# A change to a kernel

A Trainium2 kernel in raw Bass for eight cores. Each change is traced through the code before it is run; then its result is given, and at the end why.

## The inputs

From the reference program:

~~~python
D_MODEL = 2048
BATCH = 8
SEQ = 2048
DEPTH = 1
HEAD_DIM = 64
N_Q_HEADS = D_MODEL // HEAD_DIM
N_KV_HEADS = 4
GQA_GROUP = N_Q_HEADS // N_KV_HEADS
WINDOW = 128
GLA_HEADS = 4
GLA_DK = (D_MODEL // 2) // GLA_HEADS
GLA_DV = D_MODEL // GLA_HEADS
GLA_GATE_RANK = 16
GLA_GATE_NORMALIZER = 16.0
GLA_CHUNK = 64
FFN_HIDDEN = ((8 * D_MODEL // 3 + 255) // 256) * 256
RMS_EPS = 1e-6
MASK_VALUE = -1e30
IN_WIDTHS = (
    N_Q_HEADS * HEAD_DIM,
    N_KV_HEADS * HEAD_DIM,
    N_KV_HEADS * HEAD_DIM,
    GLA_HEADS * GLA_DK,
    GLA_HEADS * GLA_DK,
    GLA_HEADS * GLA_DV,
    GLA_GATE_RANK,
    GLA_HEADS * GLA_DV,
    D_MODEL,
    D_MODEL,
)
D_IN = sum(IN_WIDTHS)
kernel_name = "hybrid_swa_sink_gla_swiglu_block"
def setup_inputs(seed: int = 0) -> dict:
    key = jax.random.key(seed)
    ks = jax.random.split(key, 14)
    f32 = jnp.float32
    def normal(k, shape, scale):
        return jax.random.normal(k, shape, f32) * scale
    return {
        "x": jax.random.normal(ks[0], (BATCH, SEQ, D_MODEL), f32),
        "norm1_w": 1.0 + normal(ks[1], (DEPTH, D_MODEL), 0.02),
        "w_in": normal(ks[2], (DEPTH, D_MODEL, D_IN), D_MODEL ** -0.5),
        "gla_gate_w2": normal(ks[3], (DEPTH, GLA_GATE_RANK, GLA_HEADS * GLA_DK), GLA_GATE_RANK ** -0.5),
        "gla_gate_b": normal(ks[4], (DEPTH, GLA_HEADS * GLA_DK), 0.02),
        "attn_sinks": normal(ks[5], (DEPTH, N_Q_HEADS), 0.5),
        "gla_norm_w": 1.0 + normal(ks[6], (DEPTH, GLA_DV), 0.02),
        "w_out": normal(ks[7], (DEPTH, D_MODEL, D_MODEL), D_MODEL ** -0.5),
        "norm2_w": 1.0 + normal(ks[8], (DEPTH, D_MODEL), 0.02),
        "w_ffn_gate": normal(ks[9], (DEPTH, D_MODEL, FFN_HIDDEN), D_MODEL ** -0.5),
        "w_ffn_up": normal(ks[10], (DEPTH, D_MODEL, FFN_HIDDEN), D_MODEL ** -0.5),
        "w_ffn_down": normal(ks[11], (DEPTH, FFN_HIDDEN, D_MODEL), FFN_HIDDEN ** -0.5),
        "final_norm_w": 1.0 + normal(ks[12], (D_MODEL,), 0.02),
    }
~~~

## The kernel

This version passes the check below. Parts that the changes do not touch are left out, as marked.

~~~python
import numpy as np
import concourse.bass as bass
import concourse.mybir as mybir
from collections import deque
from concourse.bass_utils import run_bass_kernel_spmd
F32 = mybir.dt.float32
BF16 = mybir.dt.bfloat16
AF = mybir.ActivationFunctionType
ALU = mybir.AluOpType
AX = mybir.AxisListType
D = 2048
T = 2048
HT = 1024
NTL = HT // 128
KC = D // 128
FF = 5632
HC = FF // 128
DIN = 12816
O_AQ, O_AK, O_AV, O_GQ, O_GK, O_GV, O_GLR, O_GR, O_GA, O_GB = (
    0, 2048, 2304, 2560, 3584, 4608, 6656, 6672, 8720, 10768)
EPS = 1e-6
NEG = -30000.0
KB = 1024
CELLS = 8
PIECES = (8, 8, 7, 7, 7, 7)
POFF = (0, 8, 16, 23, 30, 37)
LAST = len(PIECES) - 1
FIRST = ([((O_AV, 256), (O_GLR, 16)), KC * 272], [((O_AK, 256),), KC * 256], [((O_AQ, 512),), KC * 512],
         [((O_GA, 512),), KC * 512])
class Signal:
    def __init__(self, nc, name, values, step=1):
        self.sem = nc.alloc_semaphore(name=name)
        self.name = name
        self.step = step
        self.n = 0
        self.values = values.setdefault(name, {})
        self.final = values["final"]
    def up(self, key):
        self.n += self.step
        assert not self.final or self.values[key] == self.n, (self.name, key)
        self.values[key] = self.n
        return self.sem, self.step
    def at(self, key):
        return self.values[key] if self.final else self.values.get(key, self.step)
class Queue:
    def __init__(self, engine):
        self.e = engine
        self.seen = {}
    def wait_ge(self, sig, key):
        v = sig.at(key)
        if self.seen.get(sig.name, 0) < v:
            self.e.wait_ge(sig.sem, v)
            self.seen[sig.name] = v
def sb(nc, name, off, shape, dt):
    n = 1
    for s in shape:
        n *= s
    flat = nc.alloc_sbuf_tensor_at(name, [128, n], dt, offset=off)[:, :]
    if len(shape) == 1:
        return flat
    if len(shape) == 2:
        return flat.rearrange("p (a b) -> p a b", a=shape[0])
    return flat.rearrange("p (a b c) -> p a b c", a=shape[0], b=shape[1])
NBIG, NUP, NDN = 30, HC, 4 * len(PIECES)
NHALF = NBIG + NUP + NDN
NLOADS = 2 * NHALF
def cells_of(i):
    half, n = divmod(i, NHALF)
    ring = 4 - 4 * half
    if n < NBIG:
        c = 2 * ((n + 2 * half) % 4)
        return c, c + 1
    if n < NBIG + NUP:
        return ring + (n - NBIG) % 4,
    return (ring + n - NBIG - NUP) % CELLS,
def turned_by_dma(h, t):
    return h < 3 or t < 4
def banks_of(u):
    return (0, 1, 2, 3) if u % 2 == 0 else (4, 5, 6, 7)
def make_plan():
    plan = []
    put = plan.append
# ... lines 83 to 85 left out
    def bank(pool, *freed):
        lst = pools[pool]
        b = lst[turn[pool] % len(lst)]
        turn[pool] += 1
        return b, hold(b, *freed)
    def hold(b, *freed):
        before, held[b] = held[b], freed
        return before
# ... lines 94 to 96 left out
    def load():
        i = count["load"]
        if i == NLOADS or any(cell_busy[c] for c in cells_of(i)):
            return False
        put(("load", i, sum([cell_freed[c] for c in cells_of(i)], ())))
        for c in cells_of(i):
            cell_busy[c] = True
        count["load"] = i + 1
        return True
    def take():
        i = count["take"]
        count["take"] = i + 1
        return i
    def done_with(i, key):
        free_cells(cells_of(i), key)
    def free_cells(cells, key):
        for c in cells:
            cell_busy[c], cell_freed[c] = False, (key,)
        while load():
            pass
    chain_q, side_q, par = deque(), deque(), []
    def step(q):
        while q:
            try:
                next(q[0])
                return
            except StopIteration:
                q.popleft()
    def step_all():
        for gen in list(par):
            try:
                next(gen)
            except StopIteration:
                par.remove(gen)
    def tick():
        step(chain_q)
        step(side_q)
        step_all()
    def drain_par():
        while par:
            step_all()
    def drain(q):
        while q:
            for _ in q.popleft():
                pass
    def spaced(gen):
        for _ in gen:
            yield
            yield
    def sleep(n):
        for _ in range(n):
            yield
    def turned(norm, half, t, qs):
        for q in qs:
            b, prev = bank("s", ("d_nm", ("x", norm, half, t, q)))
            put(("turn", norm, half, t, q, b, prev))
    def norm1_tile(t):
        put(("n1_sq", 0, t))
        yield
        put(("n1_sc", 0, t))
        yield
        turned(1, 0, t, range(2))
        yield
    def norm1_next():
        yield from sleep(24)
        ready = ()
        for tiles, after in (((0,), (2,)), ((1,), (3,)), ((2,), (4,)), ((3,), (5,)), ((4, 5), (6, 7)), ((6, 7), ())):
            for u in tiles:
                put(("n1_sq", 1, u))
                yield
            for u in ready:
                put(("x_mul", u))
            yield
            for u in tiles:
                put(("n1_sc", 1, u))
                yield
            for u in tiles:
                for q in range(4):
                    put(("x_turn", u, q))
                    yield
            yield from sleep(21 - 6 * len(tiles))
            for u in after:
                put(("x_load", 1, u))
            yield
            yield
            ready = tiles
        for u in ready:
            put(("x_mul", u))
        yield
    def norm2_tile(half, t):
        put(("n2_sc", half, t))
        yield
        turned(2, half, t, (0, 1))
        yield
    def glr_tile(half, t):
        yield
        yield
        b, prev = bank("s", ("a_pj", ("glr", half, t)))
        put(("glr", half, t, b, prev))
        yield
    def w2_split():
        for i in range(5):
            put(("w2", i))
            yield
            if i == 0:
                yield
    def attention(half):
        n = 32
        for i in range(n + 3):
            if 0 <= i - 3:
                put(("at_mask", half, i - 3))
            if 0 <= i - 1 < n:
                put(("at_sum", half, i - 1))
            if i < n:
                prev = sum([hold(b, ("d_at", ("sel", half, i))) for b in (3, 4, 5, 6)], ())
                put(("at_score", half, i, prev))
            yield
            if i < n:
                put(("at_exp", half, i))
            if 0 <= i - 3:
                prev = hold(7, ("d_at", ("out", half, i - 3)))
                put(("at_pv", half, i - 3, prev))
            if 0 <= i - 1 < n:
                put(("at_turn", half, i - 1))
            yield
    gate_bank = ["s"]
    def gates_pre(half, h, tb):
        for dk in range(2):
            key = (half, h, tb, dk)
            b, prev = bank(gate_bank[0], ("a_gt", ("l",) + key))
            put(("gt_mm", half, h, tb, dk, b, prev))
            yield
        put(("gt_log", half, h, tb))
        yield
        put(("gt_sub", half, h, tb))
        for dk in range(2):
            yield
            put(("gt_scan", half, h, tb, dk))
        yield
        put(("gt_mid", half, h, tb))
        yield
    def gates_side(half, h):
        yield from gates_pre(half, h, 0)
        put(("gt_eg", half, h, 0))
        put(("gt_ei", half, h, 0))
        yield
        yield from gates_pre(half, h, 1)
    def chain_pair(half, h, t0):
        def c1(t):
            ba, pa = bank("s", ("d_ch", ("am", half, h, t)))
            bk, pk = (None, None) if turned_by_dma(h, t) else bank("s", ("a_ch", ("kt", half, h, t)))
            put(("c1", half, h, t, ba, pa, bk, pk))
        def c2(t):
            bo, po = bank("s", ("d_ch", ("G", half, h, t)))
            b0, p0 = bank("s", ("d_ch", ("S", half, h, t, 0)))
            b1, p1 = bank("s", ("d_ch", ("S", half, h, t, 1)))
            put(("c2", half, h, t, bo, po, (b0, b1), (p0, p1)))
            if turned_by_dma(h, t):
                put(("G_turn", half, h, t))
        def c3(t):
            b, p = (None, None) if turned_by_dma(h, t) else bank("s", ("d_ch", ("mT", half, h, t)))
            put(("c3", half, h, t, b, p))
# ... lines 259 to 284 left out
        for tb in range(2):
# ... lines 286 to 299 left out
        def settle():
            drain(chain_q)
            gate_bank[0] = "s"
            if h == 0 and half == 0:
                put(("v_prev",))
            if h + 1 < 4:
                side_q.append(gates_side(half, h + 1))
            put(("s_init", half, h))
            put(("k_turn", half, h))
# ... lines 309 to 367 left out
        def classic(sub, tb):
            n = 2 * tb + sub
            bg, pg = bank("m", ("a_ff", ("s", half, n)))
            put(("fg", half, n, sub, tb, ig, bg, pg))
            tick()
            bu, pu = bank("m", ("d_ff", (half, sub, tb)))
            put(("fu", half, n, sub, tb, iu, bu, pu))
            if (sub, tb) == (1, 1):
                done_with(ig, ("p_ff", ("g", half, n)))
                done_with(iu, ("p_ff", ("u", half, n)))
            tick()
# ... lines 379 to 403 left out
        up = u % 2
# ... lines 405 to 410 left out
        def product(m, b, first):
            put(("prod", half, u, m, i, b, done[b] if first else (), first))
            if m % 2:
                tick()
        def w_sum(name):
            if u + 1 < NUP:
                put(("w_sum", half, u + 1, name))
# ... lines 418 to 438 left out
    def final_first(t):
        put(("f_sum", 0, t))
        for g in range(4):
            put(("f_ld", t, g))
            yield
        yield from sleep(2)
        for g in range(4):
            put(("f_sc", t, g))
            yield
            put(("f_st", t, g))
        yield from sleep(3)
    def scale_last():
        for g in range(3):
            put(("t_pre", g))
            yield
    def tail_last(t):
        put(("f_sum", 1, t))
        put(("t_last", t))
        yield
    def tail_tile(t):
        put(("f_sum", 1, t))
        yield
        put(("t_tile", t))
        if t in (0, 1):
            yield
            put(("t_ld", t + 2))
# ... lines 465 to 511 left out
    norm1 = [norm1_tile(t) for t in range(NTL)]
    def norm_step(t, n=1):
        if t < NTL:
            for _ in range(n):
                next(norm1[t])
# ... lines 517 to 521 left out
    for half in range(2):
# ... lines 523 to 525 left out
        iv, ik = take(), take()
        if half == 0:
            norm_step(0)
            norm_step(1)
            for _ in range(3):
                load()
            norm_step(0, 2)
            norm_step(1)
        for t in range(NTL):
            if half == 0:
                norm_step(t + 2)
                norm_step(t + 1)
                norm_step(t + 2)
            b, prev = bank("m", ("a_pj", ("v", half, t)))
            put(("v", half, t, iv, b, prev))
            par.append(glr_tile(half, t))
            tick()
        for tb in range(2):
            for kp in range(2):
                b, prev = bank("m", ("d_k", (1, half, tb, kp)), ("a_pj", ("k", 0, half, tb, kp)))
# ... lines 546 to 554 left out
        for kvh in range(4):
            iq, ig = take(), take()
            for tb in range(2):
# ... lines 558 to 562 left out
                    tick()
                for pr in range(4):
                    b, prev = bank("m", ("a_pj", ("g", half, kvh, tb, pr)))
                    put(("g", half, kvh, tb, pr, ig, b, prev))
                    if pr == 3 and tb == 1:
                        done_with(ig, ("p_pj", ("g", half, kvh, tb, pr)))
                    if (kvh, tb, pr) == (0, 0, 1):
                        chain_q.append(attention(half))
                    tick()
            if kvh == 1:
                gate_bank[0] = "m"
                side_q.append(spaced(gates_side(half, 0)))
        drain(side_q)
# ... lines 576 to 582 left out
def build_program(nc, values):
    def din(name, shape):
        return nc.dram_tensor(name, list(shape), F32, kind="ExternalInput").ap()
# ... lines 586 to 601 left out
    out = nc.dram_tensor("out", [T, D], F32, kind="ExternalOutput").ap()
    hd = nc.dram_tensor("hd", [T, D], F32, kind="Internal").ap()
    w2d = nc.dram_tensor("w2d", [96, 1024], BF16, kind="Internal").ap()
    sd = nc.dram_tensor("sd", [4, 128, 1024], F32, kind="Internal").ap()
# ... lines 606 to 612 left out
    def at(off, shape, dt):
        n = 4 if dt == F32 else 2
        for s in shape:
            n *= s
        assert off + n <= 212736, (off, shape)
        names[0] += 1
        return off, n, names[0], shape, dt
    def alloc(name, off, shape, dt):
        off, _, i, shape, dt = at(off, shape, dt)
        return sb(nc, "%s%d" % (name, i), base + off, shape, dt)
# ... lines 623 to 638 left out
    XO = C0 + 64 * KB
    X = alloc("X", XO, [KC, HT], BF16)
    MT = XO + 32 * KB
    mT = alloc("mT", MT, [KC, HT], BF16)
    M0 = MT + 32 * KB
# ... lines 644 to 646 left out
    kT = [alloc("kT", M0 + o_ * KB, [HT], BF16) for o_ in (44, 46, 36, 38)]
    vT = alloc("vT", M0 + 8 * KB, [NTL, 256], BF16)
    a_sel = alloc("a_sel", M0 + 12 * KB, [8, 128], F32)
    a_P = [alloc("a_P", M0 + o_ * KB, [8, 128], BF16) for o_ in (16, 18, 68)]
    a_q = [alloc("a_q", M0 + o_ * KB, [4, 512], BF16) for o_ in (40, 20)]
    a_sg = [alloc("a_sg", M0 + o_ * KB, [4, 512], BF16) for o_ in (32, 24)]
    a_tmp = [alloc("a_tmp", M0 + o_ * KB, [512], F32) for o_ in (28, 30)]
    a_pc = [alloc("a_pc", M0 + o_ * KB, [8, 128], BF16) for o_ in (0, 70)]
    a_pp = alloc("a_pp", M0 + 2 * KB, [8, 128], BF16)
    a_sm = [alloc("a_sm", M0 + 4 * KB + 256 * j, [2, 8], F32) for j in range(4)]
    a_sd = [alloc("a_sd", M0 + 5 * KB + 256 * j, [5, 8], F32) for j in range(4)]
    nsink = alloc("nsink", M0 + 6 * KB, [32], F32)
    Sst = [alloc("Sst", M0 + 4 * KB * j, [2, 512], F32) for j in range(2)]
    Sbf = [alloc("Sbf", M0 + 8 * KB + 2 * KB * j, [2, 512], BF16) for j in range(2)]
    g_v = [alloc("g_v", M0 + (12 + j) * KB, [512], BF16) for j in range(4)]
    g_rs = [alloc("g_rs", M0 + (16 + j) * KB, [512], BF16) for j in range(4)]
    g_tmp = [alloc("g_tmp", M0 + (20 + 2 * j) * KB, [512], F32) for j in range(2)]
    g_S2 = [alloc("g_S2", M0 + (24 + 2 * j) * KB, [512], F32) for j in range(2)]
# ... lines 665 to 693 left out
    xs = [dict([(n, alloc("xs", C0 + (32 * h + 8 + 8 * j) * KB, [8, 512], BF16)) for j, n in enumerate("ABC")],
               D=xq[0, 1], E=xq[1, 0]) for h in range(2)]
# ... lines 696 to 703 left out
    ps = [nc.alloc_psum_tensor("ps%d" % i, [128, 512], F32) for i in range(3)]
    psS = nc.alloc_psum_tensor("psS", [128, 4, 512], F32)
    ps += [psS[:, i, :] for i in range(4)]
    ps.append(nc.alloc_psum_tensor("ps7", [128, 512], F32))
    sview = psS[:, :, :].rearrange("p b (c k) -> p (b c) k", c=2)
    def turned8(b):
        return ps[b][:, :].bitcast(BF16).rearrange("p (a b) -> p a b", a=8)
    def turned_view(b):
        return ps[b][:, 0:256].bitcast(BF16).rearrange("p (a b) -> p a b", a=4)
    def flat(ap):
        return ap.rearrange("p a b -> p (a b)")
    def col(j):
        return stat[:, j:j + 1]
    def norm_cols(norm, t):
        j = {1: 0, 2: 24, "f": 48, "g": 72}[norm] + 3 * t
        return col(j), col(j + 1), col(j + 2)
    def xbuf(half, t):
        return xn0[t] if half == 0 else xnr[t % 2]
    def hview(half, t, g):
        r0 = half * HT + t * 128
        return hd[r0:r0 + 128, g * 512:(g + 1) * 512]
    def oview(half, t, g):
        r0 = half * HT + t * 128
        return out[r0:r0 + 128, g * 512:(g + 1) * 512]
# ... lines 728 to 733 left out
        for kvh in range(1, 4):
# ... lines 735 to 750 left out
    def weights(i):
        c = cells_of(i)
        return wsl[c[0] // 2] if len(c) == 2 else wcl[c[0]]
    def slot_cols(i, n):
        return weights(i)[:, 0:KC * n].rearrange("p (k c) -> p k c", k=KC)
    def w_quarter(i, r, c):
        return slot_cols(i, 256)[:, 8 * r:8 * r + 8, 128 * c:128 * c + 128]
    def w_extra(half, u, name):
        return wx[half][(3 * u + "ADE".index(name)) % 4]
    def ff_load(half, u):
        return half * NHALF + NBIG + u
    def sig(name, step=1):
        return Signal(nc, name, values, step)
    def dsig(name):
        return Signal(nc, name, values, 16)
    p_tr, p_pj, p_at, p_ch, p_wo, p_ff, p_dn = [sig(s) for s in (
        "p_tr", "p_pj", "p_at", "p_ch", "p_wo", "p_ff", "p_dn")]
    a_nm, a_pj, a_at, a_gt, a_gl, a_ch, a_wo, a_ff, a_dn, a_fin = [sig(s) for s in (
        "a_nm", "a_pj", "a_at", "a_gt", "a_gl", "a_ch", "a_wo", "a_ff", "a_dn", "a_fin")]
    d_c, d_nm, d_k, d_at, d_w2, d_gt, d_gl, d_ch, d_wo, d_ff, d_dn, d_fin, d_xs, d_ws = [sig(s) for s in (
        "d_c", "d_nm", "d_k", "d_at", "d_w2", "d_gt", "d_gl", "d_ch", "d_wo", "d_ff", "d_dn", "d_fin", "d_xs", "d_ws")]
    g_rs_, g_sp, g_sg, g_at, g_mi, g_gb, g_ch, g_ff, g_fin = [sig(s) for s in (
        "g_rs", "g_sp", "g_sg", "g_at", "g_mi", "g_gb", "g_ch", "g_ff", "g_fin")]
    l_c = [dsig("l_c%d" % i) for i in range(6)]
    l_x = [dsig("l_x%d" % i) for i in range(8)]
    l_xr = [dsig("l_xr%d" % i) for i in range(2)]
    l_w = [dsig("l_w%d" % i) for i in range(CELLS)]
    l_f = [dsig("l_f%d" % i) for i in range(4)]
    s_f = [dsig("s_f%d" % i) for i in range(4)]
    l_w2r, s_w2, l_w2, l_gn, l_fn = [dsig(s) for s in ("l_g2r", "s_g2", "l_g2", "l_gn", "l_fn")]
    x_at = [dsig("x_at%d" % i) for i in range(2)]
    x_kt = [dsig("x_kt%d" % i) for i in range(2)]
    x_G = [dsig("x_G%d" % i) for i in range(2)]
    x_n = [dsig("x_n%d" % i) for i in range(2)]
    l_S = [dsig("l_S%d" % i) for i in range(2)]
    s_S = [dsig("s_S%d" % i) for i in range(2)]
    l_h = [dsig("l_h%d" % i) for i in range(8)]
# ... lines 788 to 794 left out
    def tensor_program(pe):
        on = Queue(pe)
        def bank_free(prev):
            for s, key in prev:
                on.wait_ge(signals[s], key)
        def loaded(i):
            on.wait_ge(l_w[cells_of(i)[0]], (i, len(loads[i]) - 1))
        def group(o, lhs, rhs, n=KC):
            for k in range(n):
                ins = pe.matmul(o, lhsT=lhs(k), rhs=rhs(k), start=k == 0, stop=k == n - 1)
            return ins
        def turned4(tv, src, n=4):
            for j in range(n):
                ins = pe.transpose(out=tv[:, j, :], in_=src(j), identity=identb)
            return ins
        def feat(i, c0, tb, b, n=512):
            w = slot_cols(i, n)
            return group(ps[b][:, :], lambda k: w[:, k, c0:c0 + 128], lambda k: X[:, k, tb * 512:(tb + 1) * 512])
        def tok(i, n, t, b):
            w = slot_cols(i, n)
            return group(ps[b][:, 0:n], lambda k: X[:, k, t * 128:(t + 1) * 128], lambda k: w[:, k, 0:n])
        def x_block(norm, half, tb):
            for t in range(tb * 4, tb * 4 + 4):
                on.wait_ge(d_nm, ("x", norm, half, t, 1))
        for kind, *st in plan:
# ... lines 820 to 845 left out
            elif kind in ("q", "g"):
                half, kvh, tb, pr, i, b, prev = st
                loaded(i)
                bank_free(prev)
                feat(i, pr * 128, tb, b).then_inc(*p_pj.up((kind, half, kvh, tb, pr)))
            elif kind == "at_score":
                half, i, prev = st
# ... lines 853 to 860 left out
                for pr in range(4):
                    for hf in range(2):
                        hs = slice(hf * 64, hf * 64 + 64)
                        o = ps[3 + hf * 2 + pr // 2]
                        c0 = (pr % 2) * 256
                        q = a_q[tb][hs, pr, n * 128:(n + 1) * 128]
                        if gb > 0:
                            ins = pe.matmul(o[:, c0:c0 + 256], lhsT=q, rhs=kT[kvh][hs, (gb - 1) * 128:(gb + 1) * 128],
                                            start=True, stop=True)
                        else:
                            if half == 1:
                                pe.matmul(o[:, c0:c0 + 128], lhsT=q, rhs=kprev[hs, kvh, :], start=True, stop=True)
                            ins = pe.matmul(o[:, c0 + 128:c0 + 256], lhsT=q, rhs=kT[kvh][hs, 0:128], start=True,
                                            stop=True)
                ins.then_inc(*p_at.up(("score", half, i)))
            elif kind == "at_pv":
                half, i, prev = st
                kvh, tb, n = i // 8, i // 4 % 2, i % 4
                gb = tb * 4 + n
                on.wait_ge(d_at, ("mask", half, i))
                bank_free(prev)
                blocks = []
                if gb > 0:
                    blocks.append((vT[:, gb - 1, kvh * 64:(kvh + 1) * 64], a_pp))
                elif half == 1:
                    on.wait_ge(g_mi, "v_prev")
                    blocks.append((vprev[:, kvh, :], a_pp))
                blocks.append((vT[:, gb, kvh * 64:(kvh + 1) * 64], a_pc[i % 2]))
                for j, (v, p) in enumerate(blocks):
                    for hf in range(2):
                        ins = pe.matmul(ps[7][hf * 64:hf * 64 + 64, :], lhsT=v, rhs=p[:, hf * 4:hf * 4 + 4, :],
                                        start=j == 0, stop=j == len(blocks) - 1)
                ins.then_inc(*p_at.up(("pv", half, i)))
            elif kind == "gt_mm":
                half, h, tb, dk, b, prev = st
# ... lines 896 to 901 left out
                pe.matmul(ps[b][:, :], lhsT=w2S[0:96, h * 256 + dk * 128:h * 256 + (dk + 1) * 128],
                          rhs=glrS[0:96, tb * 512:(tb + 1) * 512], start=True, stop=True).then_inc(
                    *p_ch.up(("gt", half, h, tb, dk)))
            elif kind in ("gq", "gk"):
# ... lines 906 to 1008 left out
    def scalar_program(act):
        on = Queue(act)
        on.wait_ge(d_c, "pconst")
        act.activation(out=ssb[:, 0:1], in_=pconst[:, 0:1], func=AF.Square).then_inc(*a_nm.up("table"))
        for kind, *st in plan:
# ... lines 1014 to 1043 left out
            elif kind == "q":
                half, kvh, tb, pr, i, b, prev = st
                on.wait_ge(p_pj, ("q", half, kvh, tb, pr))
                act.copy(out=a_q[tb][:, pr, :], in_=ps[b][:, :]).then_inc(*a_pj.up(("q", half, kvh, tb, pr)))
            elif kind == "g":
                half, kvh, tb, pr, i, b, prev = st
                on.wait_ge(p_pj, ("g", half, kvh, tb, pr))
                if (kvh, tb, pr) >= (0, 0, 2):
                    before = (half, kvh, tb, pr - 2) if pr >= 2 else (half, kvh - (tb == 0), 1 - tb, pr + 2)
                    on.wait_ge(g_sg, before)
                act.activation(out=a_tmp[pr % 2], in_=ps[b][:, :], func=AF.Tanh, scale=0.5).then_inc(
                    *a_pj.up(("g", half, kvh, tb, pr)))
            elif kind == "at_score":
                half, i, prev = st
                on.wait_ge(p_at, ("score", half, i))
                if i > 0:
                    on.wait_ge(a_at, ("P", half, i - 1))
                if half == 0 and i % 8 == 0:
                    ins = act.activation(out=a_sel, in_=sview[:, :, 128:256], func=AF.Copy, scale=0.0, bias=NEG)
                else:
                    ins = act.activation(out=a_sel, in_=sview[:, :, 0:128], func=AF.Copy)
                ins.then_inc(*a_at.up(("sel", half, i)))
            elif kind == "at_exp":
                half, i = st
                on.wait_ge(d_at, ("neg", half, i))
                if i >= 3:
                    on.wait_ge(x_at[(i - 3) % 2], (half, i - 3))
                for h in range(8):
                    ins = act.activation(out=a_P[i % 3][:, h, :], in_=a_sel[:, h, :], func=AF.Exp, scale=0.125,
                                         bias=a_sm[i % 4][:, 1, h:h + 1])
                ins.then_inc(*a_at.up(("P", half, i)))
                on.wait_ge(d_at, ("sd", half, i))
                act.activation(out=a_sd[i % 4][:, 1, :], in_=a_sd[i % 4][:, 0, :], func=AF.Exp).then_inc(
                    *a_at.up(("sd", half, i)))
            elif kind == "gt_mm":
                half, h, tb, dk, b, prev = st
                on.wait_ge(d_gt, ("m", half, h, tb, dk))
                if (h, tb) > (0, 0):
                    on.wait_ge(d_gt, ("mid", half) + ((h, 0) if tb else (h - 1, 1)))
                    on.wait_ge(a_gt, ("c", half) + ((h, 0) if tb else (h - 1, 1)))
                act.activation(out=gl[:, dk, :], in_=ps[b][:, :], func=AF.Abs,
                               bias=gbias[:, h * 2 + dk:h * 2 + dk + 1]).then_inc(*a_gt.up(("l", half, h, tb, dk)))
            elif kind == "gt_log":
                half, h, tb = st
                on.wait_ge(a_gt, ("l", half, h, tb, 1))
                act.activation(out=flat(gl), in_=flat(gl), func=AF.Exp, scale=-1.0).then_inc(
                    *a_gt.up(("e", half, h, tb)))
                on.wait_ge(a_gt, ("e", half, h, tb))
                act.activation(out=flat(gl), in_=flat(gl), func=AF.Ln, bias=1.0).then_inc(
                    *a_gt.up(("n", half, h, tb)))
            elif kind == "gt_eg":
                half, h, tb = st
                on.wait_ge(d_gt, ("mid", half, h, tb))
                if (h, tb) > (0, 0):
                    on.wait_ge(d_gl, ("q", half) + ((h, 0) if tb else (h - 1, 1)) + (1,))
                act.activation(out=flat(eg), in_=flat(gm), func=AF.Exp, scale=1.0 / 16).then_inc(
                    *a_gt.up(("g", half, h, tb)))
            elif kind == "gt_ei":
# ... lines 1102 to 1210 left out
            elif kind == "dn_ev":
# ... lines 1212 to 1217 left out
                act.activation(out=junk[t % 3], in_=dst, func=AF.Square,
                               accum_out=ssb[:, 32 + t * 4 + g:32 + t * 4 + g + 1]).then_inc(*a_dn.up((half, n)))
            elif kind == "t_last":
                t, = st
# ... lines 1222 to 1228 left out
    def vector_program(dve):
        on = Queue(dve)
        tt, stt, ts = dve.tensor_tensor, dve.scalar_tensor_tensor, dve.tensor_scalar
        def out_rows(half, hc):
            if half == 1 and hc >= 36:
                for j in range(4):
                    on.wait_ge(s_f[j], NTL - 1)
        for kind, *st in plan:
            if kind == "init":
                dve.memset(pconst, -0.5).then_inc(*d_c.up("pconst"))
                on.wait_ge(l_c[1], 0)
                for j, dst in enumerate((identb, tri, trip, triq)):
                    ins = dve.tensor_copy(out=dst, in_=cst_tmp[:, j, :])
                ins.then_inc(*d_c.up("cst"))
            elif kind == "n1_sc":
                half, t = st
                on.wait_ge(g_rs_, (1, half, t))
# ... lines 1246 to 1254 left out
            elif kind == "turn":
                norm, half, t, q, b, prev = st
                on.wait_ge(p_tr, (norm, half, t, q))
                on.wait_ge(l_c[0 if norm == 1 else 2], 0)
                w = nw[:, norm - 1, q * 8:(q + 1) * 8].unsqueeze(2).to_broadcast([128, 8, 128])
                tt(out=X[:, q * 8:(q + 1) * 8, t * 128:(t + 1) * 128], in0=turned8(b), in1=w,
# ... lines 1261 to 1300 left out
            elif kind == "at_score":
# ... lines 1302 to 1305 left out
                mq = triq.bitcast(mybir.dt.uint16).unsqueeze(1).to_broadcast([128, 8, 128])
                dve.copy_predicated(a_sel, mq, sview[:, :, 128:256]).then_inc(*d_at.up(("sel", half, i)))
                on.wait_ge(d_at, ("sel", half, i))
                dve.tensor_reduce(out=sm[:, 0, :], in_=a_sel, axis=AX.X, op=ALU.max).then_inc(
                    *d_at.up(("max", half, i)))
                on.wait_ge(d_k, ("sink", half))
                on.wait_ge(d_at, ("max", half, i))
                stt(out=sm[:, 1, :], in0=sm[:, 0, :], scalar=-0.125, in1=nsink[:, kvh * 8:(kvh + 1) * 8], op0=ALU.mult,
                    op1=ALU.min).then_inc(*d_at.up(("neg", half, i)))
                on.wait_ge(d_at, ("neg", half, i))
                if i >= 4:
                    on.wait_ge(g_at, (half, i - 4))
                tt(out=sd_[:, 0, :], in0=sink[:, kvh * 8:(kvh + 1) * 8], in1=sm[:, 1, :], op=ALU.add).then_inc(
                    *d_at.up(("sd", half, i)))
            elif kind == "at_sum":
                half, i = st
                sd_ = a_sd[i % 4]
                on.wait_ge(a_at, ("sd", half, i))
                dve.tensor_reduce(out=sd_[:, 2, :], in_=a_P[i % 3], axis=AX.X, op=ALU.add).then_inc(
                    *d_at.up(("u1", half, i)))
                on.wait_ge(d_at, ("u1", half, i))
                tt(out=sd_[:, 3, :], in0=sd_[:, 2, :], in1=sd_[:, 1, :], op=ALU.add).then_inc(
                    *d_at.up(("u2", half, i)))
                on.wait_ge(d_at, ("u2", half, i))
                dve.reciprocal(out=sd_[:, 4, :], in_=sd_[:, 3, :]).then_inc(*d_at.up(("sum", half, i)))
            elif kind == "at_mask":
                half, i = st
                gb = i // 4 % 2 * 4 + i % 4
                pc = a_pc[i % 2]
                on.wait_ge(x_at[i % 2], (half, i))
                if half * NTL + gb > 0:
                    if i > 0:
                        on.wait_ge(p_at, ("pv", half, i - 1))
                    tt(out=a_pp, in0=pc, in1=trip.unsqueeze(1).to_broadcast([128, 8, 128]), op=ALU.mult).then_inc(
                        *d_at.up(("prev", half, i)))
                    on.wait_ge(d_at, ("prev", half, i))
                tt(out=pc, in0=pc, in1=tri.unsqueeze(1).to_broadcast([128, 8, 128]), op=ALU.mult).then_inc(
                    *d_at.up(("mask", half, i)))
            elif kind == "at_pv":
                half, i, prev = st
                kvh, tb, n = i // 8, i // 4 % 2, i % 4
                t_ = (tb * 4 + n) * 128
                on.wait_ge(p_at, ("pv", half, i))
                on.wait_ge(g_sg, (half, kvh, tb, 3))
                tt(out=mT[:, kvh * 4:(kvh + 1) * 4, t_:t_ + 128], in0=ps[7][:, :].rearrange("p (a b) -> p a b", a=4),
                   in1=a_sg[tb][:, :, n * 128:(n + 1) * 128], op=ALU.mult).then_inc(*d_at.up(("out", half, i)))
            elif kind == "gt_mm":
                half, h, tb, dk, b, prev = st
                on.wait_ge(p_ch, ("gt", half, h, tb, dk))
                on.wait_ge(l_c[4], 0)
                if (h, tb) > (0, 0):
                    on.wait_ge(a_gt, ("c", half) + ((h, 0) if tb else (h - 1, 1)))
                ts(out=gm[:, dk, :], in0=ps[b][:, :], scalar1=gbias[:, h * 2 + dk:h * 2 + dk + 1], scalar2=0.0,
                   op0=ALU.add, op1=ALU.min).then_inc(*d_gt.up(("m", half, h, tb, dk)))
            elif kind == "gt_sub":
                half, h, tb = st
                on.wait_ge(a_gt, ("n", half, h, tb))
                on.wait_ge(d_gt, ("m", half, h, tb, 1))
                tt(out=flat(gm), in0=flat(gm), in1=flat(gl), op=ALU.subtract).then_inc(*d_gt.up(("s", half, h, tb)))
            elif kind == "gt_scan":
                half, h, tb, dk = st
                on.wait_ge(g_mi, ("scan", half))
                on.wait_ge(d_gt, ("s", half, h, tb))
                dve.tensor_tensor_scan(out=gl[:, dk, :], data0=scanm, data1=gm[:, dk, :], initial=0.0, op0=ALU.mult,
                                       op1=ALU.add).then_inc(*d_gt.up(("c", half, h, tb, dk)))
            elif kind == "gt_mid":
                half, h, tb = st
                on.wait_ge(d_gt, ("c", half, h, tb, 1))
                v = flat(gl).rearrange("p (a b) -> p a b", a=8)
                tt(out=flat(gm).rearrange("p (a b) -> p a b", a=8), in0=v,
                   in1=v[:, :, 63:64].to_broadcast([128, 8, 128]), op=ALU.subtract).then_inc(
                    *d_gt.up(("mid", half, h, tb)))
            elif kind == "gq":
                half, h, tb, dk, i, b, prev = st
                on.wait_ge(p_pj, ("gq", half, h, tb, dk))
                on.wait_ge(a_gt, ("g", half, h, tb))
                stt(out=qd[:, dk, tb * 512:(tb + 1) * 512], in0=ps[b][:, :], scalar=1.0 / 16, in1=eg[:, dk, :],
                    op0=ALU.mult, op1=ALU.mult).then_inc(*d_gl.up(("q", half, h, tb, dk)))
# ... lines 1384 to 1407 left out
            elif kind == "c2":
                half, h, t, bo, po, bu, pu = st
                on.wait_ge(a_gt, ("c", half, h, t // 4))
                for dk in range(2):
                    S = Sst[h % 2][:, dk, :]
# ... lines 1413 to 1422 left out
            elif kind == "c3":
                half, h, t, b, prev = st
                mv = mT[:, h * 4:(h + 1) * 4, t * 128:(t + 1) * 128]
                if not turned_by_dma(h, t):
                    on.wait_ge(p_ch, ("G", half, h, t))
                    G = turned_view(b)
                else:
                    on.wait_ge(x_G[t % 2], (half, h, t))
                    G = g_GT[t % 2]
# ... lines 1432 to 1573 left out
    def gpsimd_program(pool):
        on = Queue(pool)
        tt, ts, copy = pool.tensor_tensor, pool.tensor_scalar, pool.tensor_copy
        def rstd(cols, n, f, key):
            ss, mean, r = cols
            ts(out=mean, in0=ss, scalar1=f / n, scalar2=f * EPS, op0=ALU.mult, op1=ALU.add).then_inc(
                *g_rs_.up(("mean",) + key))
            on.wait_ge(d_c, "pconst")
            on.wait_ge(g_rs_, ("mean",) + key)
            tt(out=r, in0=mean, in1=pconst[:, 0:1], op=ALU.pow).then_inc(*g_rs_.up(key))
        for kind, *st in plan:
# ... lines 1585 to 1668 left out
            elif kind == "at_sum":
                half, i = st
                P = a_P[i % 3]
# ... lines 1672 to 1727 left out
    def sync_program(sp):
        on = Queue(sp)
        for kind, *st in plan:
            if kind == "init":
                sp.dma_start(out=nw[:, 0, :], in_=n1).then_inc(*l_c[0].up(0))
                sp.dma_start(out=cst_tmp, in_=cst).then_inc(*l_c[1].up(0))
                sp.dma_start(out=nw[:, 1, :], in_=n2).then_inc(*l_c[2].up(0))
                sp.dma_start(out=sink, in_=sink_l).then_inc(*l_c[3].up(0))
                sp.dma_start(out=gbias, in_=gb_d).then_inc(*l_c[4].up(0))
                sp.dma_start(out=w2m, in_=w2m_d).then_inc(*l_c[5].up(0))
            elif kind == "w2_load":
                on.wait_ge(s_w2, 0)
                on.wait_ge(x_n[0], (NTL - 2, 3))
                sp.dma_start(out=w2S[0:96, :], in_=w2d).then_inc(*l_w2.up("w2"))
            elif kind == "gnw":
                half, = st
                if half == 1:
                    on.wait_ge(a_dn, (0, 31))
                sp.dma_start(out=gnws, in_=gnw).then_inc(*l_gn.up(half))
            elif kind == "w2":
                i, = st
                if i == 0:
                    sp.dma_start(out=wt[0][0:96, :], in_=w2r).then_inc(*l_w2r.up(0))
                elif i == 4:
                    on.wait_ge(d_w2, "w2")
                    sp.dma_start(out=w2d, in_=w2S[0:96, :]).then_inc(*s_w2.up(0))
            elif kind == "at_turn":
                half, i = st
                on.wait_ge(g_at, (half, i))
                if i >= 2:
                    on.wait_ge(p_at, ("pv", half, i - 2))
                sp.dma_start_transpose(out=a_pc[i % 2], in_=flat(a_P[i % 3])).then_inc(*x_at[i % 2].up((half, i)))
            elif kind == "x_turn":
                t, q = st
                on.wait_ge(d_nm, ("sc", 1, 1, t))
                sp.dma_start_transpose(out=X[:, q * 4:(q + 1) * 4, t * 128:(t + 1) * 128],
                                       in_=xnr[t % 2][:, q * 512:(q + 1) * 512]).then_inc(*x_n[t % 2].up((t, q)))
            elif kind == "k_turn":
                half, h = st
                on.wait_ge(d_at, ("out", half, 31))
                for tb in range(2 if turned_by_dma(h, NTL - 1) else 1):
                    on.wait_ge(d_gl, ("k", half, h, tb, 1))
                    if h > 0:
                        on.wait_ge(p_ch, ("u", half, h - 1, tb * 4 + 3, 1))
                    for dk in range(2):
                        sp.dma_start_transpose(out=g_kt[tb][:, :, dk * 128:(dk + 1) * 128],
                                               in_=ki[:, dk, tb * 512:(tb + 1) * 512]).then_inc(
                            *x_kt[tb].up((half, h, dk)))
            elif kind == "G_turn":
# ... lines 1777 to 1780 left out
                elif h > 0:
                    on.wait_ge(d_ch, ("mT", half, h - 1, t + 6))
                sp.dma_start_transpose(out=g_GT[t % 2], in_=g_G[t % 2]).then_inc(*x_G[t % 2].up((half, h, t)))
            elif kind == "s_init":
                half, h = st
# ... lines 1786 to 1893 left out
def build_nc():
    values = {"final": False}
    build_program(bass.Bass("TRN2", target_bir_lowering=False), values)
    values["final"] = True
    nc = bass.Bass("TRN2", target_bir_lowering=False)
    build_program(nc, values)
    return nc
def _consts():
    j = np.arange(128)[:, None]
    i = np.arange(128)[None, :]
    cst = np.zeros((128, 4, 128), np.float32)
    cst[:, 0, :] = np.eye(128, dtype=np.float32)
    cst[:, 1, :] = np.where(j <= i, 1.0, 0.0)
    cst[:, 2, :] = np.where(j > i, 1.0, 0.0)
    cst[:, 3, :] = np.where(i <= j, 1.0, 0.0)
    return cst
def _w2m():
    m = np.zeros((128, 4), np.float32)
    for blk, piece in enumerate((0, 1, 2, 0, 1, 0)):
        m[blk * 16:(blk + 1) * 16, piece] = 1.0
    return m
def _col_layout(v):
    return np.ascontiguousarray(np.asarray(v, np.float32).reshape(KC, 128).T)
def _run(w, cols):
    b = np.concatenate([w[:, c:c + n] for c, n in cols], axis=1).reshape(KC, 128, -1)
    return np.ascontiguousarray(b.transpose(1, 0, 2).reshape(128, -1))
def make_in_maps(inputs, ncores=8):
# ... lines 1921 to 1926 left out
    shared = {
# ... lines 1928 to 1938 left out
        "w2r": np.ascontiguousarray(np.tile(f(inputs["gla_gate_w2"])[0], (6, 1))),
# ... lines 1940 to 1949 left out
def kernel(**inputs):
    nc = build_nc()
    in_maps = make_in_maps(inputs, 8)
    res = run_bass_kernel_spmd(nc, in_maps, core_ids=list(range(8)))
    return np.stack([np.asarray(r["out"], dtype=np.float32) for r in res.results], axis=0)
~~~

## The check

Each version is built for the chip and then run in the instruction-level simulator with its race detector on. The run must end, and the outputs must be finite and agree with the reference within bounds. A version can fail by a data race, a semaphore race, a deadlock, NaN or inf, wrong values, a read of memory that it has not written, or a refusal by the build. The simulator fills memory that was never written with NaN and refuses most reads of bytes that still belong to an earlier tile. The race detector takes semaphore waits and drains, with what follows from them, as order. Queue order serves between TensorE's matmuls and transposes, except in the row-tile case below; on another engine it does not order a compute instruction's write after an earlier compute instruction's read, whatever the distance. It also counts as data races, when nothing orders them, two engines on one PSUM bank and 32-partition quadrant, reads included; two matmuls from different row tiles of one tiling mode into one bank and quadrant; and two Pool instructions in which different Q7 cores both read or both write the same 16 partitions, the cores being counted from each operand's start partition. A wait on an engine's compute instruction covers its earlier compute instructions. Most reads of SBUF or PSUM bytes last written under another tensor's name are refused, padding included.

## Change 1, to the kernel above

~~~diff
--- before.py
+++ after.py
@@ -155,8 +155,9 @@
         yield
         put(("n1_sc", 0, t))
         yield
-        turned(1, 0, t, range(2))
-        yield
+        for q in range(2):
+            turned(1, 0, t, (q,))
+            yield
     def norm1_next():
         yield from sleep(24)
         ready = ()
@@ -202,9 +203,9 @@
                 yield
     def attention(half):
         n = 32
-        for i in range(n + 3):
-            if 0 <= i - 3:
-                put(("at_mask", half, i - 3))
+        for i in range(n + 4):
+            if 0 <= i - 4:
+                put(("at_mask", half, i - 4))
             if 0 <= i - 1 < n:
                 put(("at_sum", half, i - 1))
             if i < n:
@@ -213,9 +214,9 @@
             yield
             if i < n:
                 put(("at_exp", half, i))
-            if 0 <= i - 3:
-                prev = hold(7, ("d_at", ("out", half, i - 3)))
-                put(("at_pv", half, i - 3, prev))
+            if 0 <= i - 4:
+                prev = hold(7, ("d_at", ("out", half, i - 4)))
+                put(("at_pv", half, i - 4, prev))
             if 0 <= i - 1 < n:
                 put(("at_turn", half, i - 1))
             yield
@@ -223,7 +224,7 @@
     def gates_pre(half, h, tb):
         for dk in range(2):
             key = (half, h, tb, dk)
-            b, prev = bank(gate_bank[0], ("a_gt", ("l",) + key))
+            b, prev = bank(gate_bank[0], ("a_gt", ("l",) + key), ("d_gt", ("m",) + key))
             put(("gt_mm", half, h, tb, dk, b, prev))
             yield
         put(("gt_log", half, h, tb))
@@ -529,13 +530,14 @@
             norm_step(1)
             for _ in range(3):
                 load()
-            norm_step(0, 2)
+            norm_step(0, 3)
             norm_step(1)
         for t in range(NTL):
             if half == 0:
                 norm_step(t + 2)
                 norm_step(t + 1)
                 norm_step(t + 2)
+                norm_step(t + 1)
             b, prev = bank("m", ("a_pj", ("v", half, t)))
             put(("v", half, t, iv, b, prev))
             par.append(glr_tile(half, t))
@@ -566,7 +568,7 @@
                     put(("g", half, kvh, tb, pr, ig, b, prev))
                     if pr == 3 and tb == 1:
                         done_with(ig, ("p_pj", ("g", half, kvh, tb, pr)))
-                    if (kvh, tb, pr) == (0, 0, 1):
+                    if (kvh, tb, pr) == (0, 0, 0):
                         chain_q.append(attention(half))
                     tick()
             if kvh == 1:
@@ -651,11 +653,11 @@
     a_q = [alloc("a_q", M0 + o_ * KB, [4, 512], BF16) for o_ in (40, 20)]
     a_sg = [alloc("a_sg", M0 + o_ * KB, [4, 512], BF16) for o_ in (32, 24)]
     a_tmp = [alloc("a_tmp", M0 + o_ * KB, [512], F32) for o_ in (28, 30)]
-    a_pc = [alloc("a_pc", M0 + o_ * KB, [8, 128], BF16) for o_ in (0, 70)]
+    a_pc = [alloc("a_pc", M0 + o_ * KB, [8, 128], BF16) for o_ in (0, 70, 6)]
     a_pp = alloc("a_pp", M0 + 2 * KB, [8, 128], BF16)
-    a_sm = [alloc("a_sm", M0 + 4 * KB + 256 * j, [2, 8], F32) for j in range(4)]
-    a_sd = [alloc("a_sd", M0 + 5 * KB + 256 * j, [5, 8], F32) for j in range(4)]
-    nsink = alloc("nsink", M0 + 6 * KB, [32], F32)
+    a_sm = [alloc("a_sm", M0 + 4 * KB + 64 * j, [2, 8], F32) for j in range(4)]
+    a_sd = [alloc("a_sd", M0 + 4 * KB + 256 + 192 * j, [5, 8], F32) for j in range(4)]
+    nsink = alloc("nsink", M0 + 5 * KB, [32], F32)
     Sst = [alloc("Sst", M0 + 4 * KB * j, [2, 512], F32) for j in range(2)]
     Sbf = [alloc("Sbf", M0 + 8 * KB + 2 * KB * j, [2, 512], BF16) for j in range(2)]
     g_v = [alloc("g_v", M0 + (12 + j) * KB, [512], BF16) for j in range(4)]
@@ -778,7 +780,7 @@
     l_f = [dsig("l_f%d" % i) for i in range(4)]
     s_f = [dsig("s_f%d" % i) for i in range(4)]
     l_w2r, s_w2, l_w2, l_gn, l_fn = [dsig(s) for s in ("l_g2r", "s_g2", "l_g2", "l_gn", "l_fn")]
-    x_at = [dsig("x_at%d" % i) for i in range(2)]
+    x_at = [dsig("x_at%d" % i) for i in range(3)]
     x_kt = [dsig("x_kt%d" % i) for i in range(2)]
     x_G = [dsig("x_G%d" % i) for i in range(2)]
     x_n = [dsig("x_n%d" % i) for i in range(2)]
@@ -865,8 +867,10 @@
                         c0 = (pr % 2) * 256
                         q = a_q[tb][hs, pr, n * 128:(n + 1) * 128]
                         if gb > 0:
-                            ins = pe.matmul(o[:, c0:c0 + 256], lhsT=q, rhs=kT[kvh][hs, (gb - 1) * 128:(gb + 1) * 128],
-                                            start=True, stop=True)
+                            for r in (0, 64):
+                                k0 = (gb - 1) * 128 + r
+                                ins = pe.matmul(o[r:r + 64, c0 + r:c0 + r + 192], lhsT=q[:, r:r + 64],
+                                                rhs=kT[kvh][hs, k0:k0 + 192], start=True, stop=True)
                         else:
                             if half == 1:
                                 pe.matmul(o[:, c0:c0 + 128], lhsT=q, rhs=kprev[hs, kvh, :], start=True, stop=True)
@@ -885,7 +889,7 @@
                 elif half == 1:
                     on.wait_ge(g_mi, "v_prev")
                     blocks.append((vprev[:, kvh, :], a_pp))
-                blocks.append((vT[:, gb, kvh * 64:(kvh + 1) * 64], a_pc[i % 2]))
+                blocks.append((vT[:, gb, kvh * 64:(kvh + 1) * 64], a_pc[i % 3]))
                 for j, (v, p) in enumerate(blocks):
                     for hf in range(2):
                         ins = pe.matmul(ps[7][hf * 64:hf * 64 + 64, :], lhsT=v, rhs=p[:, hf * 4:hf * 4 + 4, :],
@@ -1067,17 +1071,18 @@
                 half, i = st
                 on.wait_ge(d_at, ("neg", half, i))
                 if i >= 3:
-                    on.wait_ge(x_at[(i - 3) % 2], (half, i - 3))
+                    on.wait_ge(x_at[i % 3], (half, i - 3))
                 for h in range(8):
                     ins = act.activation(out=a_P[i % 3][:, h, :], in_=a_sel[:, h, :], func=AF.Exp, scale=0.125,
-                                         bias=a_sm[i % 4][:, 1, h:h + 1])
+                                         bias=a_sm[i % 4][:, 1, h:h + 1], accum_out=a_sd[i % 4][:, 2, h:h + 1])
                 ins.then_inc(*a_at.up(("P", half, i)))
                 on.wait_ge(d_at, ("sd", half, i))
                 act.activation(out=a_sd[i % 4][:, 1, :], in_=a_sd[i % 4][:, 0, :], func=AF.Exp).then_inc(
                     *a_at.up(("sd", half, i)))
             elif kind == "gt_mm":
                 half, h, tb, dk, b, prev = st
-                on.wait_ge(d_gt, ("m", half, h, tb, dk))
+                on.wait_ge(p_ch, ("gt", half, h, tb, dk))
+                on.wait_ge(l_c[4], 0)
                 if (h, tb) > (0, 0):
                     on.wait_ge(d_gt, ("mid", half) + ((h, 0) if tb else (h - 1, 1)))
                     on.wait_ge(a_gt, ("c", half) + ((h, 0) if tb else (h - 1, 1)))
@@ -1236,6 +1241,7 @@
         for kind, *st in plan:
             if kind == "init":
                 dve.memset(pconst, -0.5).then_inc(*d_c.up("pconst"))
+                dve.memset(psS[:, :, :], 0.0)
                 on.wait_ge(l_c[1], 0)
                 for j, dst in enumerate((identb, tri, trip, triq)):
                     ins = dve.tensor_copy(out=dst, in_=cst_tmp[:, j, :])
@@ -1321,9 +1327,6 @@
                 half, i = st
                 sd_ = a_sd[i % 4]
                 on.wait_ge(a_at, ("sd", half, i))
-                dve.tensor_reduce(out=sd_[:, 2, :], in_=a_P[i % 3], axis=AX.X, op=ALU.add).then_inc(
-                    *d_at.up(("u1", half, i)))
-                on.wait_ge(d_at, ("u1", half, i))
                 tt(out=sd_[:, 3, :], in0=sd_[:, 2, :], in1=sd_[:, 1, :], op=ALU.add).then_inc(
                     *d_at.up(("u2", half, i)))
                 on.wait_ge(d_at, ("u2", half, i))
@@ -1331,8 +1334,8 @@
             elif kind == "at_mask":
                 half, i = st
                 gb = i // 4 % 2 * 4 + i % 4
-                pc = a_pc[i % 2]
-                on.wait_ge(x_at[i % 2], (half, i))
+                pc = a_pc[i % 3]
+                on.wait_ge(x_at[i % 3], (half, i))
                 if half * NTL + gb > 0:
                     if i > 0:
                         on.wait_ge(p_at, ("pv", half, i - 1))
@@ -1754,9 +1757,9 @@
             elif kind == "at_turn":
                 half, i = st
                 on.wait_ge(g_at, (half, i))
-                if i >= 2:
-                    on.wait_ge(p_at, ("pv", half, i - 2))
-                sp.dma_start_transpose(out=a_pc[i % 2], in_=flat(a_P[i % 3])).then_inc(*x_at[i % 2].up((half, i)))
+                if i >= 3:
+                    on.wait_ge(p_at, ("pv", half, i - 3))
+                sp.dma_start_transpose(out=a_pc[i % 3], in_=flat(a_P[i % 3])).then_inc(*x_at[i % 3].up((half, i)))
             elif kind == "x_turn":
                 t, q = st
                 on.wait_ge(d_nm, ("sc", 1, 1, t))
~~~

### Trace

1. The hunks in order.
   - `norm1_tile` puts one `turn` per yield, so a tile has four steps.
   - `attention` runs 36 trips; `at_mask` and `at_pv` lag by 4.
   - `gates_pre` frees its bank on `a_gt l` and also `d_gt m`.
   - `norm_step` counts follow the extra yield.
   - Attention is queued at g pr 0 instead of pr 1.
   - `a_pc` gets a third buffer at M0+6 KB; `a_sm`, `a_sd` and `nsink` are packed into 4 to 5 KB+128.
   - `x_at` has three semaphores.
   - Score matmuls for gb > 0 are split into two 64-query halves of 192 columns.
   - `at_pv`, `at_mask`, `at_turn` and `at_exp` index modulo 3.
   - The exps gain `accum_out`, and the DVE sum `u1` goes.
   - ACT's `gt_mm` waits on `p_ch` and `l_c[4]` instead of `d_gt m`.
   - DVE init memsets `psS`.

2. Norm steps. Does any `next` run past the end, or does a v tile start before its X? Tile 0 gets 1+3 = 4 calls, all of its steps. Tile 1 gets 2 before the loop and 2 at t = 0. Tile 2 gets 2 at t = 0 and 2 at t = 1. Tile t+1 therefore has both turns put in trip t, ahead of `put(("v", half, t, ...))` for t+1. No generator reaches a fifth call. Closed.

3. Layout. `a_sm` is 64 bytes at a 64-byte step, ending at 4 KB+256. `a_sd` is 160 bytes at a 192-byte step, from 4 KB+256 to 4 KB+992. `nsink` takes 128 bytes from 5 KB. `a_pc[2]` takes 2048 bytes from 6 to 8 KB, and `vT` begins at 8 KB. No overlap among these. `Sst[1]` covers 4 to 8 KB in the later phase. In half 1 the first write of `a_pc[2]` is turn 2, behind `g_at (1, 2)`, which follows DVE work that waited on `d_k sink` for half 1; `nsink` lay in the same `Sst[1]` bytes before. The waits of `s_init` are left out, but the chain of head 0 lies between `out 31` and head 1's use of `Sst[1]`.

4. Pipeline depth. `at_turn(i)` is put in trip i+1, just after `at_pv(i-3)` in the same trip, and waits for `("pv", half, i - 3)`. That pv waits for mask i-3, which waits for `x_at[i % 3]` at (half, i-3). So each semaphore has one DMA in flight, and the old `a_pc[i % 3]` has been read before it is replaced. For i = 3: turn 3 waits pv 0, mask 0, turn 0, with no cycle. For i = 31: trip 32 puts pv 28 before turn 31; trip 35 puts mask 31 and pv 31. `a_pp` is single, and mask i waits pv i-1, put one trip earlier. Exp i waits for the DMA that read `a_P[i % 3]`, at (half, i-3), on the right semaphore. Closed.

5. Earlier start. Counting ticks from 1 in kvh 0, attention's first step is tick 5, after the four q's. Score 4 is at tick 13, after the tb = 1 q's at ticks 9 to 12. pv 3 is put at tick 5+14+1 = 20, before the g of kvh 1, tb 0 at tick 21 reuses `a_sg[0]`. The baseline gives 7+12+1 = 20, the same. Closed.

6. Split scores. For r = 64, rhs columns run from (gb-1)*128+64 to (gb+1)*128, inside `kT`; output partitions are 64..127 and columns c0+64..c0+255. Operand starts 0 and 64 are legal tile positions. hf 0 writes banks 3 and 4, hf 1 banks 5 and 6, so the two row tiles never share a bank. What stays unwritten? Queries 0..63 lack current keys 64..127; queries 64..127 lack previous keys 0..63. `triq` (key <= query) picks current keys; the first gap is never picked, and the second is copied into `a_sel` by ACT, then overwritten by `copy_predicated`. The copied stale values are finite, being old data or the memset's zeros. Each matmul has `start=True` and nothing accumulates. The signal sits on the last matmul, and the Trainium skill's TensorE page has matmuls completing in program order. Closed.

7. The memset of `psS`. It precedes the `cst` copies on DVE, and `d_c cst` comes from the last of those copies. A transpose needs `identb`, so a wait on `cst` covers the memset. That PE wait is on a line left out. The matmuls on X follow DVE's `d_nm`.

8. `accum_out`. It writes fp32 row 2 of `a_sd[i % 4]`. The earlier reader of that row, `u2` of i-4, is on DVE before `neg` of i, which exp i waits for. The new reader waits on `a_at sd`, a later ACT instruction that covers the eight exps. The removed block held only the wait on its own `u1`. GpSimd's lines in `at_sum` are partly left out. The sum is now taken before bf16 rounding, a small difference. Closed.

9. Gates. PE writes `ps[b]` in `gt_mm` and raises `p_ch`. DVE then runs `ts(out=gm[:, dk, :], in0=ps[b][:, :], ...)` after `on.wait_ge(p_ch, ("gt", half, h, tb, dk))`, `l_c[4]` and, past the first block, `a_gt c` of the previous block. ACT runs `act.activation(out=gl[:, dk, :], in_=ps[b][:, :], func=AF.Abs, ...)`. Its old wait on `d_gt ("m", ...)` placed it after DVE's read of that bank; the new waits are the same `p_ch` key and `l_c[4]`. Both engines thus read all 128 partitions of one bank once the matmul is done.

10. Could something else order the two reads? For (h, tb) = (0, 0), dk 0, ACT has only `p_ch` and `l_c[4]`, and DVE has the same two. Neither waits on the other's `l` or `m` of this key. For later blocks ACT also waits `d_gt mid` and `a_gt c` of the previous block, and DVE waits `a_gt c` of it; all of these precede the current block. For dk 1, ACT follows its own dk 0 instruction and DVE follows its own; no cross wait exists. The new `("d_gt", ("m",) + key)` in the bank's freed list guards PE's next write, not ACT against DVE. `gt_sub` waits for `a_gt n`, after both reads.

11. Is a read beside a read harmless? The Trainium skill's page on PSUM says that ScalarE and VectorE reading one bank and quadrant at once raise the collision error, reads included. The check counts that pair as a data race. The removed wait on `d_gt m` was the order, and the pair recurs for every half, h, tb and dk.

12. Weighing. Steps 2 to 8 close on the printed lines, with some waits unseen. Steps 9 to 11 leave an unordered ACT and DVE pair on one PSUM bank on every schedule, first met at half 0, h 0, tb 0, dk 0. The values themselves would likely be right. The forecast is a data race reported at the gate reads.

Verdict before the run: it fails with a data race (chance of passing: 4 in 100).

### Result

The version failed with a data race.

~~~text
PsumBankConflict: PSUM bank conflict (core 0): DVE READ(ps0) and the earlier Activation READ(ps0) both use PSUM bank 0, partitions 0-31, and nothing orders them: the earlier instruction is Activation instruction #216 and engine DVE is only synchronized with Activation instructions through #215.
Prior Instruction I-19582 : ACT Activation out=[dt.float32@gl91_133_set:[[1024, 128], [1, 512]]] in=[dt.float32@ps0_set:[[512, 128], [1, 512]], dt.float32@gbias5_47_set:[[8, 128], [1, 1]], 1, 0] func=ActivationFunctionType.Abs  update:S[a_gt]++1
Current Instruction I-23404 : DVE TensorScalarPtr out=[dt.float32@gm90_132_set:[[1024, 128], [1, 512]]] in=[dt.float32@ps0_set:[[512, 128], [1, 512]], dt.float32@gbias5_47_set:[[8, 128], [1, 1]], 0] op0=AluOpType.add reverse0=False op1=AluOpType.min reverse1=False apply_transpose=False is_tensor_scalar_addr=False is_scalar_tensor_tensor=False is_tensor_tensor_scan=False negate_second_output=False  update:S[d_gt]++1
~~~

## Trying a fix

Steps 9 to 11 found it: Activation #216, the `AF.Abs` read of `ps0`, and DVE's `TensorScalarPtr` read into `gm` share bank 0, DVE being synchronized only through #215. A repair must order the pair; ACT's wait on `d_gt` `m` does so, as before the change.

~~~diff
--- before.py
+++ after.py
@@ -1082,5 +1082,5 @@
             elif kind == "gt_mm":
                 half, h, tb, dk, b, prev = st
-                on.wait_ge(p_ch, ("gt", half, h, tb, dk))
+                on.wait_ge(d_gt, ("m", half, h, tb, dk))
                 on.wait_ge(l_c[4], 0)
                 if (h, tb) > (0, 0):
~~~

ACT now reads each gate bank only after DVE's `m` read, which itself waits for the matmul, so both conflicts and the missing matmul wait are covered. DVE needs nothing from ACT's `l` of the same key, so no cycle arises. The remaining risk is a fault hidden behind this one: half 1's first write of `a_pc[2]` over `Sst[1]`, the split scores, or left-out waits. These look sound, so a pass is likely. Chance of passing: 86 in 100.

The patched version passed the check.

The run confirms that ACT's wait on `("m", half, h, tb, dk)` cures the fault; the patched version was not run on a chip. It gives up only the start of `AF.Abs` before DVE's read. The forecast's "both conflicts" is false: steps 9 to 11 and the message show one kind of conflict, between two reads. Its "missing matmul wait" fits only the patched version: the failing version had ACT's wait on `p_ch`, and the patch drops it because `m` implies it. The kept `l_c[4]` wait repeats one that DVE makes before `m`. The pass does not prove each other hunk alone.

## Why change 1 failed

The rule that decides the case is that two engines may not use one PSUM bank and 32-partition quadrant unordered, reads included. It comes from the check and from the Trainium skill's PSUM page. Before the change, ACT's wait on `m` placed its read after DVE's.

A chip would be harmed if the reads overlap (not run): that page gives colliding readers mostly wrong data, besides `PSUM_COLLISION`.

The trace in hindsight. The forecast was right. Steps 9 to 11 decided it.

Step 12 is false, for a chip on which the reads overlap, in "The values themselves would likely be right": the PSUM page says colliding readers mostly get wrong data.

Step 5 is false in "The baseline gives 7+12+1 = 20, the same". The baseline queues attention at g pr 1, whose tick is 6, so its pv 3 is put at tick 6+12+1 = 19, one tick earlier than in the change. The conclusion stands, because 20 is still before 21.

Recounted and holding: four calls per norm tile, the packed offsets, the changed version's ticks 13 and 20, the unwritten score quarters.

Step 7 rested on an unseen wait, and steps 3 and 8 partly on left-out lines. The patched version leaves the memset, the packing, the split scores and `accum_out` as they were, so in the simulator its pass settles those doubts for them together; on a chip they are not run.

To carry over. When a wait between two engines that read the same PSUM bank is replaced by a wait on the producing matmul, check that some wait still orders the two reads, since reads of one bank and quadrant collide too.
